# Mixing phase: the key and query turn through DRAM in one store and four loads each, with new tile layouts, a new home for the query tile, and a reordered Pool and PE schedule

A Trainium2 kernel in raw Bass, reviewed for correctness before it was run.

## The reference

~~~python
import jax, jax.numpy as jnp
from jax import lax
import numpy as np
D_MODEL = 2048
BATCH = 1
SEQ = 256
DEPTH = 1
N_HEADS = 16
HEAD_DIM = 128
ATTN_WIDTH = N_HEADS * HEAD_DIM
MOBA_BLOCK = 256
MOBA_TOPK = 3
Q_CHUNK = 64
CONV_WIDTH = 1024
CONV_KERNEL = 31
D_FF = 5632
LN_EPS = 1e-5
DN_ALPHA = (2 * DEPTH) ** 0.25
DN_BETA = (8 * DEPTH) ** -0.25
IN_SPLITS = [ATTN_WIDTH, ATTN_WIDTH, ATTN_WIDTH, 2 * CONV_WIDTH, D_MODEL, D_MODEL]
IN_COLS = sum(IN_SPLITS)
kernel_name = "moba_conformer_gated_hybrid_deepnorm"
def alibi_slopes():
    return jnp.asarray(np.array([2.0 ** (-8.0 * (h + 1) / N_HEADS) for h in range(N_HEADS)], dtype=np.float32))
def layer_norm(x, g, b):
    xf = x.astype(jnp.float32)
    mu = jnp.mean(xf, -1, keepdims=True)
    var = jnp.mean(jnp.square(xf - mu), -1, keepdims=True)
    return ((xf - mu) * lax.rsqrt(var + LN_EPS)).astype(x.dtype) * g + b
def swiglu(x, wg, wu, wd):
    return (jax.nn.silu(x @ wg) * (x @ wu)) @ wd
def moba_attention(q, k, v):
    B, H, S, Dh = q.shape
    L = MOBA_BLOCK
    nb = -(-S // L)
    pad = ((0, 0), (0, 0), (0, nb * L - S), (0, 0))
    kp = jnp.pad(k, pad)
    vp = jnp.pad(v, pad)
    k_blk = kp.reshape(B, H, nb, L, Dh)
    v_blk = vp.reshape(B, H, nb, L, Dh)
    k_mean = jnp.mean(k_blk.astype(jnp.float32), axis=3)
    q_blk = jnp.arange(S) // L
    gate = jnp.einsum('bhsd,bhnd->bhsn', q.astype(jnp.float32), k_mean)
    past = jnp.arange(nb)[None, :] < q_blk[:, None]
    gate = jnp.where(past, gate, -jnp.inf)
    n_sel = min(MOBA_TOPK, nb)
    _, sel_idx = lax.top_k(gate, n_sel)
    sel_valid = jnp.arange(n_sel)[None, :] < q_blk[:, None]
    scale = HEAD_DIM ** -0.5
    slopes = alibi_slopes()
    sl4 = slopes.reshape(1, H, 1, 1)
    sl5 = slopes.reshape(1, H, 1, 1, 1)
    bi = jnp.arange(B)[:, None, None, None]
    hi = jnp.arange(H)[None, :, None, None]
    def chunk(c):
        t0 = c * Q_CHUNK
        t = t0 + jnp.arange(Q_CHUNK)
        q_c = lax.dynamic_slice_in_dim(q, t0, Q_CHUNK, axis=2)
        idx_c = lax.dynamic_slice_in_dim(sel_idx, t0, Q_CHUNK, axis=2)
        val_c = lax.dynamic_slice_in_dim(sel_valid, t0, Q_CHUNK, axis=0)
        k_sel = k_blk[bi, hi, idx_c]
        v_sel = v_blk[bi, hi, idx_c]
        s_sel = idx_c[..., None] * L + jnp.arange(L)
        sc_sel = jnp.einsum('bhqd,bhqnld->bhqnl', q_c, k_sel).astype(jnp.float32) * scale
        sc_sel = sc_sel - sl5 * (t[:, None, None] - s_sel).astype(jnp.float32)
        sc_sel = jnp.where(val_c[:, :, None], sc_sel, -jnp.inf)
        own0 = (t0 // L) * L
        k_own = lax.dynamic_slice_in_dim(kp, own0, L, axis=2)
        v_own = lax.dynamic_slice_in_dim(vp, own0, L, axis=2)
        s_own = own0 + jnp.arange(L)
        sc_own = jnp.einsum('bhqd,bhld->bhql', q_c, k_own).astype(jnp.float32) * scale
        sc_own = sc_own - sl4 * (t[:, None] - s_own[None, :]).astype(jnp.float32)
        sc_own = jnp.where(s_own[None, :] <= t[:, None], sc_own, -jnp.inf)
        scores = jnp.concatenate([sc_sel.reshape(B, H, Q_CHUNK, n_sel * L), sc_own], axis=-1)
        p = jax.nn.softmax(scores, axis=-1)
        p_sel = p[..., :n_sel * L].reshape(B, H, Q_CHUNK, n_sel, L).astype(v.dtype)
        p_own = p[..., n_sel * L:].astype(v.dtype)
        return (jnp.einsum('bhqnl,bhqnld->bhqd', p_sel, v_sel)
                + jnp.einsum('bhql,bhld->bhqd', p_own, v_own))
    outs = lax.map(chunk, jnp.arange(S // Q_CHUNK))
    return outs.transpose(1, 2, 0, 3, 4).reshape(B, H, S, Dh)
def conformer_conv(u, w_dw, b_dw, ln_g, ln_b, w_pw2):
    a, g = jnp.split(u, 2, axis=-1)
    h = a * jax.nn.sigmoid(g)
    h = lax.conv_general_dilated(h, w_dw, window_strides=(1,), padding=[(CONV_KERNEL - 1, 0)],
                                 dimension_numbers=('NWC', 'WIO', 'NWC'),
                                 feature_group_count=CONV_WIDTH) + b_dw
    h = jax.nn.silu(layer_norm(h, ln_g, ln_b))
    return h @ w_pw2
def token_mixer(h, w_in, conv_dw, conv_db, conv_ln_g, conv_ln_b, w_conv_out, w_attn_out, w_out):
    B, S, _ = h.shape
    z = h @ w_in
    q, k, v, u, ga, gc = jnp.split(z, list(np.cumsum(IN_SPLITS)[:-1]), axis=-1)
    to_heads = lambda t: t.reshape(B, S, N_HEADS, HEAD_DIM).transpose(0, 2, 1, 3)
    o = moba_attention(to_heads(q), to_heads(k), to_heads(v))
    y_attn = o.transpose(0, 2, 1, 3).reshape(B, S, ATTN_WIDTH) @ w_attn_out
    y_conv = conformer_conv(u, conv_dw, conv_db, conv_ln_g, conv_ln_b, w_conv_out)
    merged = jax.nn.sigmoid(ga) * y_attn + jax.nn.sigmoid(gc) * y_conv
    return merged @ w_out
def setup_inputs(seed: int = 0) -> dict:
    key = jax.random.key(seed)
    ks = jax.random.split(key, 24)
    f32 = jnp.float32
    nrm = lambda k, shape, s: jax.random.normal(k, shape, f32) * s
    gain = lambda k, n: 1.0 + nrm(k, (DEPTH, n), 0.02)
    bias = lambda k, n: nrm(k, (DEPTH, n), 0.02)
    return {
        "x": jax.random.normal(ks[0], (BATCH, SEQ, D_MODEL), f32),
        "ln1_g": gain(ks[1], D_MODEL), "ln1_b": bias(ks[2], D_MODEL),
        "ffn1_wg": nrm(ks[3], (DEPTH, D_MODEL, D_FF), D_MODEL ** -0.5),
        "ffn1_wu": nrm(ks[4], (DEPTH, D_MODEL, D_FF), D_MODEL ** -0.5),
        "ffn1_wd": nrm(ks[5], (DEPTH, D_FF, D_MODEL), DN_BETA * D_FF ** -0.5),
        "w_in": nrm(ks[6], (DEPTH, D_MODEL, IN_COLS), D_MODEL ** -0.5),
        "conv_dw": nrm(ks[7], (DEPTH, CONV_KERNEL, 1, CONV_WIDTH), CONV_KERNEL ** -0.5),
        "conv_db": bias(ks[8], CONV_WIDTH),
        "conv_ln_g": gain(ks[9], CONV_WIDTH), "conv_ln_b": bias(ks[10], CONV_WIDTH),
        "w_conv_out": nrm(ks[11], (DEPTH, CONV_WIDTH, D_MODEL), DN_BETA * CONV_WIDTH ** -0.5),
        "w_attn_out": nrm(ks[12], (DEPTH, ATTN_WIDTH, D_MODEL), DN_BETA * ATTN_WIDTH ** -0.5),
        "w_out": nrm(ks[13], (DEPTH, D_MODEL, D_MODEL), DN_BETA * D_MODEL ** -0.5),
        "ln2_g": gain(ks[14], D_MODEL), "ln2_b": bias(ks[15], D_MODEL),
        "ffn2_wg": nrm(ks[16], (DEPTH, D_MODEL, D_FF), D_MODEL ** -0.5),
        "ffn2_wu": nrm(ks[17], (DEPTH, D_MODEL, D_FF), D_MODEL ** -0.5),
        "ffn2_wd": nrm(ks[18], (DEPTH, D_FF, D_MODEL), DN_BETA * D_FF ** -0.5),
        "ln3_g": gain(ks[19], D_MODEL), "ln3_b": bias(ks[20], D_MODEL),
    }
def reference(x, ln1_g, ln1_b, ffn1_wg, ffn1_wu, ffn1_wd, w_in, conv_dw, conv_db, conv_ln_g, conv_ln_b,
              w_conv_out, w_attn_out, w_out, ln2_g, ln2_b, ffn2_wg, ffn2_wu, ffn2_wd, ln3_g, ln3_b):
    h = x
    for l in range(DEPTH):
        h = layer_norm(DN_ALPHA * h + 0.5 * swiglu(h, ffn1_wg[l], ffn1_wu[l], ffn1_wd[l]), ln1_g[l], ln1_b[l])
        mix = token_mixer(h, w_in[l], conv_dw[l], conv_db[l], conv_ln_g[l], conv_ln_b[l],
                          w_conv_out[l], w_attn_out[l], w_out[l])
        h = layer_norm(DN_ALPHA * h + mix, ln2_g[l], ln2_b[l])
        h = layer_norm(DN_ALPHA * h + 0.5 * swiglu(h, ffn2_wg[l], ffn2_wu[l], ffn2_wd[l]), ln3_g[l], ln3_b[l])
    return h
_drawn_inputs = setup_inputs
def setup_inputs(seed=0):
    import zlib
    import numpy as np
    out = dict(_drawn_inputs(seed))
    spreads = {}
    factors = {'ln1_g': 2.681,
     'ln1_b': 2.69,
     'conv_db': 8.0,
     'conv_ln_g': 160.699,
     'conv_ln_b': 168.867,
     'ln2_g': 2.757,
     'ln2_b': 2.718,
     'ln3_g': 24.644,
     'ln3_b': 24.365}
    for name, (base, spread) in spreads.items():
        noise = np.random.default_rng([zlib.crc32(name.encode()), seed]).standard_normal(out[name].shape)
        drawn = base * np.exp(spread * noise) if base else spread * noise
        out[name] = __import__('jax').numpy.asarray(drawn.astype(out[name].dtype))
    for name, factor in factors.items():
        out[name] = (out[name] * factor).astype(out[name].dtype)
    return out
~~~

## The kernel before

This version passed the check below.

Parts that the change does not touch are left out, as marked.

~~~python
from contextlib import ExitStack
import numpy as np
import concourse.bass as bass
from concourse import mybir
F32 = mybir.dt.float32
F32R = mybir.dt.float32r
ACT = mybir.ActivationFunctionType
ALU = mybir.AluOpType
AX_X = mybir.AxisListType.X
P = 128
D = 2048
T = 256
TT = T // P
FF = 5632
H = 16
DH = 128
CC = 1024
TAPS = 31
PAD = TAPS - 1
EPS = 1e-5
ALPHA = 2.0 ** 0.25
SCALE = DH ** -0.5
COLS = 512
UK = 2
UNIT = UK * COLS
RAW = 4
SPLIT = 8
SPLIT0 = 2
GROUP = 4
KD = D // P
UD = KD // UK
KF = FF // P
UF = KF // UK
KC = CC // P
UC = KC // UK
NFF = FF // COLS
ND = D // COLS
BLK = COLS // P
HG = 4
NG = H // HG
NORM_ORDER = ((0, 0), (0, 1), (1, 0), (1, 1), (0, 2), (0, 3), (1, 2), (1, 3))
SC = 3 * P
STEP = 32
QD = P // STEP
GK = 4
GW = GK * COLS
SLOTS = 6
MIX_SLOTS = 8
RING = 4
PIECES = KD // GK
PLAIN = 8
A11, A21, A12, A22, S1, S2, S3, S4 = range(8)
BX, BY, BZ, BW = range(4)
PARTS = ((0, 0, 1), (0, 1, 2), (1, 0, 1), (1, 1, 2), (0, 2, 4), (1, 2, 4), (2, 0, 2), (2, 2, 4), (3, 0, 2), (3, 2, 4))
PARTED = 4
WARM = 10
FULL = ("P1a", "P1b", "D1", "D2", "P5a", "P5b", "P6a", "P3a", "P6b", "P3b", "P7a", "P7b", "D3", "P4a", "P2a", "P2b",
        "D4", "P4b")
FIRST = ("P1", "P5", "P2", "u1", "P6", "u3", "P7", "P3", "g1", "D3", "P4", "g3", "D4")
HALF_SOURCE = {"P1": "qa", "P5": "qa", "P6": "qa", "P4": "qa", "P7": "ra", "P3": "ua", "P2": "ga", "u1": "rb", "u3": "ub",
               "g1": "qb", "g3": "gb"}
FULL_LOADS = {"qa": "P4a", "qb": "P4b", "ra": "P7a", "D1": "D1", "ua": "P3a", "D2": "D2", "rb": "P7b", "ub": "P3b",
              "D3": "D3", "gb": "P2b", "ga": "P2a", "D4": "D4"}
FIRST_LOADS = {"qa": "P4", "ra": "P7", "ua": "P3", "ga": "u3", "rb": "u1", "ub": "u3", "qb": "g1", "D3": "D3", "gb": "g3",
               "D4": "D4"}
MIXING = ("P1a", "P1b", "Q1", "Q2", "P5a", "P5b", "P6a", "P3a", "P6b", "P3b", "P7a", "P7b", "Q3", "P4a", "P2a", "P2b",
          "P4b", "Q4")
MIXING_LOADS = {"qa": "P4a", "qb": "P4b", "ra": "P7a", "Q1": "Q1", "ua": "P3a", "Q2": "Q2", "rb": "P7b", "ub": "P3b",
                "Q3": "Q3", "ga": "P2a", "gb": "P2b", "Q4": "Q4"}
WEIGHTS = {"qa": ("g", 0), "qb": ("g", 1), "ga": ("g", 2), "gb": ("g", 3), "ra": ("u", 0), "rb": ("u", 1), "ua": ("u", 2),
           "ub": ("u", 3)}
FULL_SUMS = ("T1a", "T3a", "T2a", "T2b", "T4b")
HALF_SUMS = (("T1", "T2", "T4"), ("T1", "T3", "T2", "T4"))
MIXING_SUMS = ("T1a", "T3a", "T2a", "T2b")
Q_COL, K_COL, V_COL, U_COL, GA_COL, GC_COL = 0, D, 2 * D, 3 * D, 3 * D + 2 * CC, 4 * D + 2 * CC
CONV_CHUNKS = (U_COL + CC, U_COL, U_COL + CC + COLS, U_COL + COLS)
BLOCK_CHUNKS = tuple((Q_COL + g * COLS, K_COL + g * COLS, V_COL + g * COLS) for g in range(NG)) + (
    (GA_COL + 2 * COLS, GA_COL, GA_COL + COLS), (GA_COL + 3 * COLS, GC_COL, GC_COL + COLS))
BLOCKS = len(BLOCK_CHUNKS)
GATE_CHUNKS = (GC_COL + 2 * COLS, GC_COL + 3 * COLS)
GATES = len(GATE_CHUNKS)
LAST_COLS = (slice(0, 2 * COLS), slice(2 * COLS, 3 * COLS), slice(3 * COLS, D))
HEADS_AT = (3, 4, 5, 6)
HEAD_TAPS = (0, 0, 0, 0, 2, 2, 3, 3, 3, 3)
BLOCK_TAPS = ((3, 3, 1, 1, 3, 1, 1, 1, 1, 1), *([HEAD_TAPS] * NG), (1, 1, 2, 2, 1, 2, 2, 2, 2, 2))
TAIL = ((9, 0), (9, 1), (10, 0), (10, 1), (10, 2), (10, 3))
TAIL_SEEDS = ((0, 0), (0, 1), (1, 0), (1, 1), (2, 0), (3, 0), (2, 1), (3, 1))
# ... lines 88 to 95 left out
class Groups:
# ... lines 97 to 174 left out
    def slots(self):
# ... lines 176 to 180 left out
        for k in range(self.begin["end"][1]):
# ... lines 182 to 195 left out
            where.append(x)
            wait.append(free[x] if free[x] >= 0 else None)
            if mix <= k < ffn1 and x in new:
                new.remove(x)
# ... lines 200 to 238 left out
def segments():
    attn_out = Segment(None, UD, 1, ND)
    conv_out = Segment(attn_out, ND * UC, ND, 1)
    mix_out = Segment(conv_out, UD, 1, ND)
    return attn_out, conv_out, mix_out
def build(nc, stream, groups, xT, x, ln, conv_ln, conv_w, conv_b, consts, out):
    attn_out, conv_out, mix_out = segments()
    G = Groups()
    slot_of, slot_wait, slot_count = G.slots()
    NM, N1 = G.begin["mix"][0], G.begin[1][0]
    assert SPLIT0 == 2 * (N1 % RING)
    bounce = nc.dram_tensor("bounce", (TT, QD, STEP, QD, BLK, STEP), F32, kind="Internal").ap()
    k_bounce = nc.dram_tensor("k_bounce", (TT, QD, STEP, QD, BLK, STEP), F32, kind="Internal").ap()
    q_bounce = nc.dram_tensor("q_bounce", (TT, QD, STEP, QD, BLK, STEP), F32, kind="Internal").ap()
    kept = nc.dram_tensor("kept", (P, TT, D), F32, kind="Internal").ap()
    heads_out = nc.dram_tensor("heads_out", (NG, P, HG, T), F32, kind="Internal").ap()
    ctx = ExitStack()
    with ctx:
        base = -(-nc.sbuf_base // 64) * 64
        top = [base]
        def place(name, shape, dt=F32, at=None):
            size = 4 * int(np.prod(shape[1:]))
            if at is None:
                at = top[0]
                top[0] += -(-size // 32) * 32
            return nc.alloc_sbuf_tensor_at(name, shape, dt, offset=at)
# ... lines 265 to 292 left out
        c_sb = ffn("c_sb", [P, TT, COLS])
        h_sq = place("h_sq", [P, TT, QD, BLK, STEP], at=c_at)
        zeros = place("zeros", [P, COLS], F32R, at=c_at)
        assert at[0] <= hid_end
        act_at = top[0]
        act_sb = place("act_sb", [P, TT, COLS])
        h_in = place("h_in", [P, TT, QD, BLK, STEP], at=act_at)
        ident = place("ident", [P, P])
        mv = place("mv", [P, TT, 2])
        var_eps = place("var_eps", [P, TT, 1])
        rstd = place("rstd", [P, TT, 1])
        minus_half = place("minus_half", [P, 1])
        smax = place("smax", [P, 2 * HG])
        nmax = place("nmax", [P, 2 * HG])
        ssum = place("ssum", [P, 2 * HG])
        rsum = place("rsum", [P, 2 * HG])
        q_sq = [place("q_sq0", [P, QD, BLK, STEP])]
        assert top[0] <= nc.sbuf_usable_end, (top[0], nc.sbuf_usable_end)
        x_stage = place("x_stage", [P, KD, T], at=h_at)
        ln_gb = {0: place("ln1_gb", [P, 2, D], at=more_at)}
        ln_gb[2] = ln_gb[0]
        oT = place("oT", [P, H, T], at=h_at)
        oT_lo = place("oT_lo", [P, H, T], F32R, at=h_at)
        oT_hi = place("oT_hi", [P, H, T], F32R, at=more_at)
        at = [c_at - 4 * GW]
        def mix(name, shape, dt=F32):
            t = place(name, shape, dt, at=at[0])
            at[0] += 4 * int(np.prod(shape[1:]))
            return t
        vt = mix("vt", [P, TT, COLS])
        ch = mix("ch", [P, KC, PAD + T])
        alibi = mix("alibi", [P, SC + H])
        cw = mix("cw", [P, KC * TAPS + KC])
        stats = mix("stats", [P, TT, ND, 6])
        assert at[0] <= hid_end
        at = [res_at]
        qT = mix("qT", [P, HG, T])
        kT = mix("kT", [P, TT, QD, BLK, STEP])
        pr_at = at[0]
        pr = mix("pr", [P, HG, SC])
        cacc = mix("cacc", [P, 2, T])
        assert at[0] <= x_at
        o_sb = place("o_sb", [P, HG, T], at=res_at)
        pT = place("pT", [P, HG, SC], at=pr_at)
        k_sb = place("k_sb", [P, TT, COLS], at=pr_at)
        q_sq.append(place("q_sq1", [P, QD, BLK, STEP], at=pr_at + 4 * TT * COLS))
        gate_q = place("gate_q", [P, TT, COLS], at=res_at + 4 * HG * T)
        s_hi_at = x_at + 4 * S1 * 2 * GK * P
        s_lo_at = raw_F_at + 4 * S1 * 2 * GK * P
        sig_a = place("sig_a", [P, ND, TT, COLS], at=s_hi_at)
        sig_c = place("sig_c", [P, ND, TT, COLS], at=s_lo_at)
        ln_gb[1] = place("ln2_gb", [P, 2, D], at=s_hi_at)
        cT_hi = place("cT_hi", [P, KC, T], F32R, at=x_at)
        cT_lo = place("cT_lo", [P, KC, T], F32R, at=x_at + 4 * KC * T)
        ct = place("ct", [P, TT, CC], at=raw_F_at)
        cgb = place("cgb", [P, 2, CC], at=raw_F_at + 4 * TT * CC)
        acc = ctx.enter_context(nc.psum_tensor("acc", [P, 4, COLS], F32))
        tb = ctx.enter_context(nc.psum_tensor("tb", [P, 4, COLS], F32))
        def sem(name):
            return ctx.enter_context(nc.semaphore(name))
# ... lines 353 to 407 left out
        cgb_loaded = sem("cgb_loaded")
        alibi_loaded = sem("alibi_loaded")
        cw_loaded = sem("cw_loaded")
        half_ready = sem("half_ready")
        ln_step = sem("ln_step")
        var_ready = sem("var_ready")
        rstd_ready = sem("rstd_ready")
        ln_ready = sem("ln_ready")
        ch_ready = sem("ch_ready")
        conv_step = sem("conv_step")
        k_squared = sem("k_squared")
        q_squared = sem("q_squared")
        k_sent = [sem(f"k_sent{t}") for t in range(TT)]
        q_sent = [sem(f"q_sent{t}") for t in range(TT)]
        kT_loaded = sem("kT_loaded")
        q_loaded = sem("q_loaded")
        qT_ready = sem("qT_ready")
        s_ready = sem("s_ready")
        smax_ready = sem("smax_ready")
        exp_ready = sem("exp_ready")
        p_ready = sem("p_ready")
        pT_ready = sem("pT_ready")
        silu_ready = sem("silu_ready")
        gated = sem("gated")
        merged = sem("merged")
        stored = sem("stored")
# ... lines 434 to 439 left out
        b_heads = b_ln1 + 8
        b_convt = b_heads + NG
        b_merge = b_convt + 4
        b_ln2 = b_merge + 2 * ND
# ... lines 444 to 446 left out
        TH = HG + HG + 2
# ... lines 448 to 506 left out
        bank_sets = (acc, tb)
        def f32(ap):
            return ap.bitcast(F32)
        block = ctx.enter_context(nc.Block())
        @block.sync
        def _(sp):
# ... lines 513 to 522 left out
            def load_once(seg):
                for j in range(seg.n):
                    load(seg, 0, j)
            def load_gb(n, dst):
                for k in range(2):
                    sp.dma_start(dst[:, k], ln[2 * n + k:2 * n + k + 1].to_broadcast([P, D])).then_inc(gb_loaded, 16)
            def load_group(k):
                if slot_wait[k] is not None:
# ... lines 531 to 572 left out
            slot_free(KG, 5)
            sp.dma_start(alibi[:], consts[:, P:P + SC + H]).then_inc(alibi_loaded, 16)
            sp.dma_start(cw[:, 0:KC * TAPS], conv_w).then_inc(cw_loaded, 16)
            sp.dma_start(cw[:, KC * TAPS:], conv_b).then_inc(cw_loaded, 16)
# ... lines 577 to 579 left out
            slot_free(KG, 7)
            sp.wait_ge(o_stored, 16 * NG)
            for g in range(NG):
                sp.dma_start(oT[:, HG * g:HG * (g + 1)], heads_out[g]).then_inc(o_loaded, 16)
# ... lines 584 to 622 left out
        def _(act):
# ... lines 624 to 632 left out
            def tile_full(seg, i, c, last, t):
                if t == 0:
                    act.wait_ge(tile0_full, seg.chunk(i, c) + 1)
                else:
                    act.wait_ge(unit_used, seg.unit(i, last) + 1)
            def block_hi(dst, bank, filled):
                act.wait_ge(tr_full, filled)
                act.activation(dst, tb[:, bank].rearrange("p (b n) -> p b n", b=BLK), ACT.Copy).then_inc(lhs_hi, 1)
            def after_norm(t0, b0, ahead):
                def piece_hi(n):
                    t, p = NORM_ORDER[n]
                    block_hi(piece(p, t)[0], 2 * t + p % 2, t0 + n + 1)
                def keep_raw(n):
                    t, p = NORM_ORDER[n]
                    act.wait_ge(lhs_lo, b0 + n + 1)
                    act.activation(raw_F[:, (S2, S3)[t], GK * p:GK * (p + 1)],
                                   tb[:, 2 * t + p % 2].rearrange("p (b n) -> p b n", b=BLK), ACT.Copy).then_inc(s_raw, 1)
                ahead(0)
                piece_hi(0)
# ... lines 652 to 674 left out
            def silu(f, b):
# ... lines 676 to 678 left out
                for t in range(TT):
                    act.activation(act_sb[:, t], bank_sets[b % 2][:, t if b == 0 else (BY, BX)[t]], ACT.Silu).then_inc(gated_ffn, 1)
            def hidden_hi(f, b):
                for t in range(TT):
                    act.wait_ge(hid_in[t], 16 * QD * (trips(f, b) + 1))
                    act.activation(by_step(hT_hi, b, t), h_in[:, t], ACT.Copy).then_inc(h_hi, 1)
            def factors_hi(f):
# ... lines 686 to 722 left out
            def empty(f, b, name):
                j, c = rows_of(b)[name]
                act.wait_ge(g_used, G.at[f, b, name] + 1)
                for t, bank in enumerate(row_banks(b, name)):
                    act.activation(res[:, t, c * COLS:(c + 1) * COLS], bank, ACT.Copy).then_inc(emptied, 1)
            def fork(f, b, dst, src, behind):
                act.wait_ge(g_used, G.at[f, b, behind] + 1)
                act.activation(dst, src, ACT.Copy).then_inc(forked, 1)
            def save(f, b, t, behind):
                act.wait_ge(hid_out[t], 16 * trips(f, b))
                fork(f, b, c_sb[:, t], bank_sets[b % 2][:, BX], behind)
            def first_block(f):
                b = 1
                X, Y, Z, W = (tb[:, bank] for bank in (BX, BY, BZ, BW))
# ... lines 737 to 762 left out
            def full_block(f, b):
                X, Y, Z, W = (bank_sets[b % 2][:, bank] for bank in (BX, BY, BZ, BW))
# ... lines 765 to 800 left out
            def silu_last(f, t):
                b = NFF - 1
                act.wait_ge(g_used, G.at[f, b, ("P2b", "P4b")[t]] + 1)
                act.wait_ge(h_lo, TT * ups(f, b))
                act.activation(act_sb[:, t], bank_sets[b % 2][:, (BY, BX)[t]], ACT.Silu).then_inc(gated_ffn, 1)
            def hidden_hi_last(f):
                for t in range(TT):
# ... lines 808 to 876 left out
            def conv_block(n):
                for t in range(TT):
                    act.wait_ge(tr_full, t_conv + 2 * n + t + 1)
                    act.activation(ch[:, BLK * n:BLK * (n + 1), PAD + t * P:PAD + (t + 1) * P],
                                   tb[:, t].rearrange("p (b n) -> p b n", b=BLK), ACT.Copy).then_inc(ch_ready, 1)
            def conv_gate(n):
                act.wait_ge(g_used, conv_used(2 * n))
                for t in range(TT):
                    act.activation(act_sb[:, t], acc[:, t], ACT.Sigmoid).then_inc(acc_out[0], 1)
            def keys_out(g, t):
                act.wait_ge(g_used, mix_used(g, ("P2b", "P4b")[t]))
                act.activation(k_sb[:, t], acc[:, (BY, BX)[t]], ACT.Copy if g < NG else ACT.Sigmoid).then_inc(k_out, 1)
            def queries_out(g):
                act.wait_ge(g_used, mix_used(g, "Q4"))
                if g < NG:
                    act.wait_ge(v_out, 2 * g + 2)
                for t in range(TT):
                    if g < NG:
                        act.activation(act_sb[:, t], tb[:, 2 + t], ACT.Copy).then_inc(q_out, 1)
                    else:
                        act.activation(gate_q[:, t], tb[:, 2 + t], ACT.Sigmoid).then_inc(q_out, 1)
            def queries_turned(g):
                act.wait_ge(q_loaded, 16 * TT * QD * (g + 1))
                if g:
                    act.wait_ge(o_stored, 16 * g)
                for t in range(TT):
                    act.activation(qT[:, :, t * P:(t + 1) * P].rearrange("p b (a n) -> p a b n", a=QD), q_sq[t][:],
                                   ACT.Copy).then_inc(qT_ready, 1)
            def exponents(g, pair):
                act.wait_ge(smax_ready, 3 * g + 3)
                for h in (2 * pair, 2 * pair + 1):
                    for q, cols in enumerate((slice(0, P), slice(P, SC))):
                        n = HG * q + h
                        act.activation(pr[:, h, cols], pr[:, h, cols], ACT.Exp, bias=nmax[:, n:n + 1], scale=SCALE,
                                       accum_out=ssum[:, n:n + 1]).then_inc(exp_ready, 1)
            def weights_turned(g, pair):
                for h in (2 * pair, 2 * pair + 1):
                    act.wait_ge(tr_full, turned(g) + HG + h + 1)
                    act.activation(pT[:, h], tb[:, h % 2, 0:SC], ACT.Copy).then_inc(pT_ready, 1)
            def heads_done(g, pair):
                act.wait_ge(tr_full, turned(g) + 2 * HG + pair + 1)
                act.activation(o_sb[:, 2 * pair:2 * pair + 2], tb[:, pair].rearrange("p (h n) -> p h n", h=2),
                               ACT.Copy).then_inc(o_ready, 1)
            def save_value(g, t, behind):
                fork("mix", g, act_sb[:, t], acc[:, BX], behind)
            def mixing_block(g):
                f = "mix"
                heads = 0 < g <= NG
                split_loaded(f, g, "P1a", "qa")
                if g:
# ... lines 927 to 956 left out
                else:
                    act.wait_ge(t3a_ready, 16 * (g - NG + 1))
                    split(f, g, "P7a", "ra")
                if heads:
# ... lines 961 to 982 left out
            def gate_out(c):
                act.wait_ge(g_used, gate_used(c))
                for t in range(TT):
                    act.activation(gate_rows_of(c)[:, t], acc[:, 2 * gate_pair(c) + t],
                                   ACT.Sigmoid).then_inc(acc_out[gate_pair(c)], 1)
            def pair_out(dst, bank, used, ready):
                act.wait_ge(g_used, used)
                act.activation(dst, bank, ACT.Sigmoid).then_inc(ready, 1)
            def heads_hi(g):
                act.wait_ge(o_loaded, 16 * NG)
                four = slice(HG * g, HG * (g + 1))
                act.activation(oT_hi[:, four], oT[:, four], ACT.Copy).then_inc(lhs_hi, 1)
# ... lines 995 to 1066 left out
        def _(dve):
# ... lines 1068 to 1075 left out
            def tile_full(seg, i, c, last, t):
                if t == 0:
                    dve.wait_ge(tile0_full, seg.chunk(i, c) + 1)
                else:
                    dve.wait_ge(unit_used, seg.unit(i, last) + 1)
            def block_lo(dst, hi_part, bank, done):
                dve.wait_ge(lhs_hi, done)
                dve.tensor_tensor(dst, tb[:, bank].rearrange("p (b n) -> p b n", b=BLK), f32(hi_part),
# ... lines 1084 to 1102 left out
            def gate_rows(f, b, between=None):
# ... lines 1104 to 1116 left out
                for t in range(TT):
                    dve.wait_ge(multiplied, TT * ups(f, b) + TT)
                    dve.transpose(h_sq[:, t].rearrange("p c b n -> p b c n"),
                                  act_sb[:, t].rearrange("p (b c n) -> p b c n", b=BLK, c=QD)).then_inc(squared, 1)
            def up_rows(f, b, t):
                bank, n = ((BZ, 2), (BW, 3))[t]
# ... lines 1123 to 1308 left out
            last_cols = slice((ND - 1) * COLS, D)
            def norm(n, b0, ahead, last_rows, dst):
                gb = ln_gb[n]
                def piece_lo(m):
# ... lines 1313 to 1432 left out
            def conv_value(c):
                dve.wait_ge(g_used, conv_used(2 * c + 1))
                for t in range(TT):
                    dve.wait_ge(acc_out[0], 2 * c + t + 1)
                    dve.tensor_tensor(act_sb[:, t], act_sb[:, t], acc[:, 2 + t], ALU.mult).then_inc(acc_out[1], 1)
            def taps(count):
                for m in range(taps_done[0], min(taps_done[0] + count, KC * TAPS)):
# ... lines 1440 to 1455 left out
            def biased_scores(g, pair):
                for h in (2 * pair, 2 * pair + 1):
                    dve.wait_ge(tr_full, turned(g) + h + 1)
                    dve.scalar_tensor_tensor(out=pr[:, h], in0=alibi[:, 0:SC],
                                             scalar=alibi[:, SC + HG * g + h:SC + HG * g + h + 1],
                                             in1=tb[:, h % 2, 0:SC], op0=ALU.mult, op1=ALU.add).then_inc(s_ready, 1)
            def maxima(g):
                dve.wait_ge(s_ready, HG * g + HG)
                dve.tensor_reduce(smax[:, 0:HG], pr[:, :, 0:P], AX_X, ALU.max).then_inc(smax_ready, 1)
                dve.tensor_reduce(smax[:, HG:2 * HG], pr[:, :, P:SC], AX_X, ALU.max).then_inc(smax_ready, 1)
                dve.wait_ge(smax_ready, 3 * g + 2)
                dve.tensor_scalar(nmax[:], smax[:], -SCALE, None, ALU.mult).then_inc(smax_ready, 1)
            def normalised(g):
# ... lines 1469 to 1471 left out
                for h in range(HG):
                    for q, cols in enumerate((slice(0, P), slice(P, SC))):
                        n = HG * q + h
                        dve.tensor_scalar(pr[:, h, cols], pr[:, h, cols], rsum[:, n:n + 1], None,
                                          ALU.mult).then_inc(p_ready, 1)
            def values(g):
                if 0 < g <= NG:
                    dve.wait_ge(tr_full, turned(g))
                for t in range(TT):
                    bank, n, behind = ((BZ, 2, "P3b"), (BW, 3, "P5b"))[t]
                    dve.wait_ge(forked, forks("mix", g, n))
                    dve.wait_ge(g_used, mix_used(g, behind))
                    if g > NG:
                        dve.wait_ge(g_used, mix_used(g, "P7b"))
                    dve.tensor_tensor(vt[:, t] if g <= NG else sig_c[:, 1, t], acc[:, bank], act_sb[:, t],
                                      ALU.subtract).then_inc(v_out, 1)
            def square(dst, src, squared_one):
                dve.transpose(dst.rearrange("p c b n -> p b c n"),
                              src.rearrange("p (b c n) -> p b c n", b=BLK, c=QD)).then_inc(squared_one, 1)
            def keys_squared(g):
                for t in range(TT):
                    dve.wait_ge(k_out, 2 * g + t + 1)
                    square(kT[:, t], k_sb[:, t], k_squared)
            def queries_squared(g):
                for t in range(TT):
                    dve.wait_ge(q_out, 2 * g + t + 1)
                    square(q_sq[t][:], act_sb[:, t], q_squared)
            def mixing_block(g):
                f = "mix"
                qa, qb, ra, ua, ub = (source(f, g, name) for name in ("qa", "qb", "ra", "ua", "ub"))
                counts = BLOCK_TAPS[g]
                heads = 0 < g <= NG
                lo_group(f, g, "P1a", "qa")
                lo_group(f, g, "P1b", "qb")
                if heads:
                    keys_squared(g - 1)
                split_done(f, g, "P1a")
                load_done(f, g, "ra")
                add(qa, qa, ra)
# ... lines 1511 to 1586 left out
            for g in range(PIECES * GATES):
                lo_gate(g)
                taps(6 if g - 1 in HEADS_AT else 8)
                if g - 1 in HEADS_AT:
# ... lines 1591 to 1593 left out
                    dve.tensor_tensor(oT_lo[:, four], oT[:, four], f32(oT_hi[:, four]),
                                      ALU.subtract).then_inc(lhs_lo, 1)
            def attn_rows(i, tiles=range(TT)):
                for t in tiles:
                    tile_full(attn_out, i - 1, 0, UD - 1, t)
# ... lines 1599 to 1711 left out
        def _(pool):
            nc.gpsimd.memset(minus_half[:], -0.5).then_inc(half_ready, 1)
            pool.wait_ge(half_ready, 1)
            def hidden_out(f, b):
                for t in range(TT):
                    pool.wait_ge(squared, TT * trips(f, b) + t + 1)
                    pool.dma_start(bounce[t].rearrange("a p c b n -> (a p) (c b n)"),
                                 h_sq[:, t].rearrange("p c b n -> p (c b n)")).then_inc(hid_out[t], 16)
            def hidden_in(f, b):
                for t in range(TT):
                    pool.wait_ge(hid_out[t], 16 * (trips(f, b) + 1))
                    for c in range(QD):
                        pool.dma_start(h_in[STEP * c:STEP * (c + 1), t].rearrange("p a b n -> p a (b n)"),
# ... lines 1725 to 1729 left out
            def round_trips(f):
                for b in range(NFF - 1):
                    if is_full(b + 1):
                        pool.wait_ge(g_lo_ready, lo_count(G.at[f, b + 1, "P1b"]))
                        add_from_hbm(f, b + 1, "qb", "rb", t1b_ready)
                    hidden_out(f, b)
                    hidden_in(f, b)
                    if is_full(b + 1):
                        k = G.load_at[f, b + 1, "rb"]
                        pool.wait_ge(g_loaded[slot_of[k]], 16 * (slot_count[k] - sum(slot_of[h] == slot_of[k] for h in range(PARTED))))
                        add_from_hbm(f, b + 1, "rb", "ub", t3b_ready)
                        pool.wait_ge(g_lo_ready, lo_count(G.at[f, b + 1, "P6a"]))
                        add_from_hbm(f, b + 1, "qa", "ga", t4a_ready)
            def power(n):
                pool.wait_ge(var_ready, n + 1)
                nc.gpsimd.tensor_tensor(rstd[:, n % TT], var_eps[:, n % TT], minus_half[:],
                                        ALU.pow).then_inc(rstd_ready, 1)
            def keep_rows():
                for n, (t, p) in enumerate(NORM_ORDER):
                    cols = slice(p * COLS, (p + 1) * COLS)
                    pool.wait_ge(ln_ready, n + 1)
                    pool.dma_start(kept[:, t, cols], res[:, t, cols]).then_inc(kept_out, 16)
            def store_heads(g):
                pool.wait_ge(o_ready, 2 * g + 2)
                pool.dma_start(heads_out[g], o_sb[:]).then_inc(o_stored, 16)
            def squares_out(g, squared_one, squares, dram, sent):
                for t in range(TT):
                    pool.wait_ge(squared_one, 2 * g + t + 1)
                    pool.dma_start(dram[t].rearrange("a p c b n -> (a p) (c b n)"),
                                   squares[t].rearrange("p c b n -> p (c b n)")).then_inc(sent[t], 16)
            def heads_in(g, sent, dst, dram, loaded_all):
                for t in range(TT):
                    pool.wait_ge(sent[t], 16 * (g + 1))
                    for c in range(QD):
                        pool.dma_start(dst[t][STEP * c:STEP * (c + 1)].rearrange("p a b n -> p a (b n)"),
                                       dram[t, :, :, c].rearrange("a p b n -> p a (b n)")).then_inc(loaded_all, 16)
            def mixing_sums(g):
                f = "mix"
                pool.wait_ge(g_lo_ready, lo_count(G.at[f, g, "P1b"]))
                add_from_hbm(f, g, "qb", "rb", t1b_ready)
                if 0 < g <= NG:
                    squares_out(g - 1, k_squared, [kT[:, t] for t in range(TT)], k_bounce, k_sent)
                    squares_out(g - 1, q_squared, [tile[:] for tile in q_sq], q_bounce, q_sent)
                    heads_in(g - 1, k_sent, [kT[:, t] for t in range(TT)], k_bounce, kT_loaded)
                    heads_in(g - 1, q_sent, [tile[:] for tile in q_sq], q_bounce, q_loaded)
                k = G.load_at[f, g, "rb"]
                pool.wait_ge(g_loaded[slot_of[k]], 16 * (slot_count[k] - sum(slot_of[h] == slot_of[k] for h in range(PARTED))))
                add_from_hbm(f, g, "rb", "ub", t3b_ready)
                if g >= NG:
                    pool.wait_ge(t_ready, G.sum_no[f, g, "T1a"])
                    add_from_hbm(f, g, "ra", "ua", t3a_ready)
                pool.wait_ge(g_lo_ready, lo_count(G.at[f, g, "P6a"]))
                add_from_hbm(f, g, "qa", "ga", t4a_ready)
                pool.wait_ge(g_lo_ready, lo_count(G.at[f, g, "P6b"]))
                add_from_hbm(f, g, "qb", "gb", t4b_ready)
            pool.wait_ge(t_ready, G.sum_no[0, 1, "T1"])
            add_from_hbm(0, 1, "ra", "ua", t3_first)
            round_trips(0)
# ... lines 1788 to 1790 left out
            for g in range(BLOCKS):
                mixing_sums(g)
                if 0 < g <= NG:
                    store_heads(g - 1)
            for n in range(2, 6):
# ... lines 1796 to 1800 left out
        def _(pe):
# ... lines 1802 to 1956 left out
            def first_block(f):
                b = 1
                X, Y, Z, W = (tb[:, bank] for bank in (BX, BY, BZ, BW))
# ... lines 1960 to 1975 left out
            def full_block(f, b):
                X, Y, Z, W = (bank_sets[b % 2][:, bank] for bank in (BX, BY, BZ, BW))
# ... lines 1978 to 2007 left out
            def tail(f, behind):
# ... lines 2009 to 2022 left out
                for t in range(TT):
                    for c in range(ND):
# ... lines 2025 to 2028 left out
                        if t == 1 and c == ND - 1 and behind:
                            behind[0]()
                            down_tile(m + c, tail_bank(c, t), b, t, False, True, {1: behind[1]}).then_inc(g_used, 1)
                        else:
                            down_tile(m + c, tail_bank(c, t), b, t, False, True).then_inc(g_used if t else rows_full, 1)
            def fill(bank):
                return pe.matmul(bank, xF_hi[:, 0, 0], xF_hi[:, 0, 0:GK].rearrange("p k n -> p (k n)"), start=True, stop=True,
# ... lines 2036 to 2063 left out
                needed = [(0, 0), (2, 0), (0, 1), (2, 1), (4, 0), (6, 0), (4, 1), (6, 1)]
                return after, {at: wait_lhs(b0 + n + 1) for n, at in enumerate(needed)}
            def first_turn():
                pe.wait_ge(ident_loaded, 16)
                turn_piece(0, 0, b_ln1)
            ffn(0, {}, {}, (first_turn, lambda: turn_piece(1, 0, b_ln1)))
            def turn_conv(n):
                for t in range(TT):
                    pe.wait_ge(acc_out[1], 2 * n + t + 1)
                    if n == 1:
                        pe.wait_ge(ch_ready, t + 1)
                    turn_act(t, t)
            def tokens(h, tiles):
                return kT[:, 0:tiles, :, h].rearrange("p t a n -> p (t a) n")
            def scores(g, pair):
                if pair:
                    pe.wait_ge(s_ready, HG * g + 2)
                else:
                    pe.wait_ge(kT_loaded, 16 * TT * QD * (g + 1))
                    pe.wait_ge(qT_ready, TT * (g + 1))
                    if g:
                        pe.wait_ge(o_ready, 2 * g)
                    else:
                        pe.wait_ge(ch_ready, 4)
                for h in (2 * pair, 2 * pair + 1):
                    pe.matmul(tb[:, h % 2, 0:P], qT[:, h, 0:P], tokens(h, 1), start=True, stop=True)
                    pe.matmul(tb[:, h % 2, P:SC], qT[:, h, P:T], tokens(h, 2), start=True,
                              stop=True).then_inc(tr_full, 1)
            def turn_p(g, pair):
                pe.wait_ge(p_ready, (2 * HG + 1) * g + 1 + 4 * (pair + 1))
                pe.wait_ge(pT_ready if pair else s_ready, HG * g + (2 if pair else HG))
                for h in (2 * pair, 2 * pair + 1):
                    turn(h % 2, [pr[:, h, n * P:(n + 1) * P] for n in range(3)])
            def outputs(g, pair):
                pe.wait_ge(pT_ready, HG * g + 3 + pair)
                pe.wait_ge(v_out, 2 * g + 2)
                for h in (2 * pair, 2 * pair + 1):
                    o = tb[:, pair, (h % 2) * T:(h % 2 + 1) * T]
                    cols = slice(h * DH, (h + 1) * DH)
                    pe.matmul(o, vt[:, 0, cols], pT[:, h, 0:T], start=True, stop=False)
                    mm = pe.matmul(o[:, P:T], vt[:, 1, cols], pT[:, h, T:SC], start=False, stop=True)
                mm.then_inc(tr_full, 1)
            def query_group(g, p):
                plain_piece(G.at["mix", g, f"Q{p + 1}"], (tb[:, 2], tb[:, 3]), p)
            def mixing_block(g):
                f = "mix"
                heads = 0 < g <= NG
                X, Y, Z, W = (acc[:, bank] for bank in (BX, BY, BZ, BW))
                if g:
                    pe.wait_ge(k_out, 2 * g)
                else:
                    pe.wait_ge(acc_out[0], 4)
                product_group(f, g, "P1a", X, A11, 0, begin=True)
                product_group(f, g, "P1b", X, A11, 1)
                if g:
                    pe.wait_ge(q_out, 2 * g)
                else:
                    turn_conv(1)
                query_group(g, 0)
                query_group(g, 1)
                if g:
                    pe.wait_ge(v_out, 2 * g)
                else:
                    pe.wait_ge(acc_out[1], 4)
                product_group(f, g, "P5a", W, S1, 0, begin=True)
                if heads:
                    scores(g - 1, 0)
                product_group(f, g, "P5b", W, S1, 1)
                wait_fork(f, g, 0)
                product_group(f, g, "P6a", X, S2, 0)
                if heads:
                    scores(g - 1, 1)
                wait_fork(f, g, 1)
                product_group(f, g, "P3a", Z, S4, 0)
                product_group(f, g, "P6b", X, S2, 1)
                product_group(f, g, "P3b", Z, S4, 1)
                wait_fork(f, g, 2)
                product_group(f, g, "P7a", X, S3, 0)
                product_group(f, g, "P7b", X, S3, 1)
                if heads:
# ... lines 2144 to 2177 left out
            def turn_conv_out(half):
                pe.wait_ge(conv_step, BLK * TAPS * (half + 1) + 2)
                pe.wait_ge(q_out, 2 * BLOCKS)
                pe.wait_ge(o_ready, 2 * NG)
                for t in range(TT):
                    turn(2 * t + half, [ch[:, BLK * half + n, PAD + t * P:PAD + (t + 1) * P] for n in range(BLK)])
# ... lines 2184 to 2232 left out
def kernel(**inputs):
# ... lines 2234 to 2249 left out
    args = [nc.dram_tensor(f"in_{n}", a.shape, mybir.dt.from_np(a.dtype), kind="ExternalInput").ap()
            for n, a in arrays.items()]
    out = nc.dram_tensor("out_0", (T, D), F32, kind="ExternalOutput").ap()
# ... lines 2253 to 2256 left out
~~~

## The change

The round trip that turns each group's keys and queries into head-major form issues one DMA per token tile on the way out and eight on the way back. Placing the token-tile axis inside the quadrant axis lets one store and four loads carry both tiles, in 1 KiB runs instead of 512 B. The query tile becomes one buffer that reuses the space of `k_sb`, and the separate `q_sq0` goes away. The key store is issued before the `qb` sum, the key load no longer waits behind the query store, and the first pair of score matmuls moves behind `P5b` to give the loads more time.

~~~diff
--- before.py
+++ after.py
@@ -247,10 +247,10 @@
     slot_of, slot_wait, slot_count = G.slots()
     NM, N1 = G.begin["mix"][0], G.begin[1][0]
     assert SPLIT0 == 2 * (N1 % RING)
     bounce = nc.dram_tensor("bounce", (TT, QD, STEP, QD, BLK, STEP), F32, kind="Internal").ap()
-    k_bounce = nc.dram_tensor("k_bounce", (TT, QD, STEP, QD, BLK, STEP), F32, kind="Internal").ap()
-    q_bounce = nc.dram_tensor("q_bounce", (TT, QD, STEP, QD, BLK, STEP), F32, kind="Internal").ap()
+    k_bounce = nc.dram_tensor("k_bounce", (QD, STEP, QD, TT, BLK, STEP), F32, kind="Internal").ap()
+    q_bounce = nc.dram_tensor("q_bounce", (QD, STEP, QD, TT, BLK, STEP), F32, kind="Internal").ap()
     kept = nc.dram_tensor("kept", (P, TT, D), F32, kind="Internal").ap()
     heads_out = nc.dram_tensor("heads_out", (NG, P, HG, T), F32, kind="Internal").ap()
     ctx = ExitStack()
     with ctx:
@@ -305,9 +305,8 @@
         smax = place("smax", [P, 2 * HG])
         nmax = place("nmax", [P, 2 * HG])
         ssum = place("ssum", [P, 2 * HG])
         rsum = place("rsum", [P, 2 * HG])
-        q_sq = [place("q_sq0", [P, QD, BLK, STEP])]
         assert top[0] <= nc.sbuf_usable_end, (top[0], nc.sbuf_usable_end)
         x_stage = place("x_stage", [P, KD, T], at=h_at)
         ln_gb = {0: place("ln1_gb", [P, 2, D], at=more_at)}
         ln_gb[2] = ln_gb[0]
@@ -326,17 +325,17 @@
         stats = mix("stats", [P, TT, ND, 6])
         assert at[0] <= hid_end
         at = [res_at]
         qT = mix("qT", [P, HG, T])
-        kT = mix("kT", [P, TT, QD, BLK, STEP])
+        kT = mix("kT", [P, QD, TT, BLK, STEP])
         pr_at = at[0]
         pr = mix("pr", [P, HG, SC])
         cacc = mix("cacc", [P, 2, T])
         assert at[0] <= x_at
         o_sb = place("o_sb", [P, HG, T], at=res_at)
         pT = place("pT", [P, HG, SC], at=pr_at)
         k_sb = place("k_sb", [P, TT, COLS], at=pr_at)
-        q_sq.append(place("q_sq1", [P, QD, BLK, STEP], at=pr_at + 4 * TT * COLS))
+        q_sq = place("q_sq", [P, QD, TT, BLK, STEP], at=pr_at)
         gate_q = place("gate_q", [P, TT, COLS], at=res_at + 4 * HG * T)
         s_hi_at = x_at + 4 * S1 * 2 * GK * P
         s_lo_at = raw_F_at + 4 * S1 * 2 * GK * P
         sig_a = place("sig_a", [P, ND, TT, COLS], at=s_hi_at)
@@ -416,10 +415,10 @@
         ch_ready = sem("ch_ready")
         conv_step = sem("conv_step")
         k_squared = sem("k_squared")
         q_squared = sem("q_squared")
-        k_sent = [sem(f"k_sent{t}") for t in range(TT)]
-        q_sent = [sem(f"q_sent{t}") for t in range(TT)]
+        k_sent = sem("k_sent")
+        q_sent = sem("q_sent")
         kT_loaded = sem("kT_loaded")
         q_loaded = sem("q_loaded")
         qT_ready = sem("qT_ready")
         s_ready = sem("s_ready")
@@ -895,13 +894,13 @@
                         act.activation(act_sb[:, t], tb[:, 2 + t], ACT.Copy).then_inc(q_out, 1)
                     else:
                         act.activation(gate_q[:, t], tb[:, 2 + t], ACT.Sigmoid).then_inc(q_out, 1)
             def queries_turned(g):
-                act.wait_ge(q_loaded, 16 * TT * QD * (g + 1))
+                act.wait_ge(q_loaded, 16 * QD * (g + 1))
                 if g:
                     act.wait_ge(o_stored, 16 * g)
                 for t in range(TT):
-                    act.activation(qT[:, :, t * P:(t + 1) * P].rearrange("p b (a n) -> p a b n", a=QD), q_sq[t][:],
+                    act.activation(qT[:, :, t * P:(t + 1) * P].rearrange("p b (a n) -> p a b n", a=QD), q_sq[:, :, t],
                                    ACT.Copy).then_inc(qT_ready, 1)
             def exponents(g, pair):
                 act.wait_ge(smax_ready, 3 * g + 3)
                 for h in (2 * pair, 2 * pair + 1):
@@ -1490,13 +1489,13 @@
                               src.rearrange("p (b c n) -> p b c n", b=BLK, c=QD)).then_inc(squared_one, 1)
             def keys_squared(g):
                 for t in range(TT):
                     dve.wait_ge(k_out, 2 * g + t + 1)
-                    square(kT[:, t], k_sb[:, t], k_squared)
+                    square(kT[:, :, t], k_sb[:, t], k_squared)
             def queries_squared(g):
                 for t in range(TT):
                     dve.wait_ge(q_out, 2 * g + t + 1)
-                    square(q_sq[t][:], act_sb[:, t], q_squared)
+                    square(q_sq[:, :, t], act_sb[:, t], q_squared)
             def mixing_block(g):
                 f = "mix"
                 qa, qb, ra, ua, ub = (source(f, g, name) for name in ("qa", "qb", "ra", "ua", "ub"))
                 counts = BLOCK_TAPS[g]
@@ -1752,27 +1751,26 @@
             def store_heads(g):
                 pool.wait_ge(o_ready, 2 * g + 2)
                 pool.dma_start(heads_out[g], o_sb[:]).then_inc(o_stored, 16)
             def squares_out(g, squared_one, squares, dram, sent):
-                for t in range(TT):
-                    pool.wait_ge(squared_one, 2 * g + t + 1)
-                    pool.dma_start(dram[t].rearrange("a p c b n -> (a p) (c b n)"),
-                                   squares[t].rearrange("p c b n -> p (c b n)")).then_inc(sent[t], 16)
+                pool.wait_ge(squared_one, TT * (g + 1))
+                pool.dma_start(dram.rearrange("a p c t b n -> (a p) (c t b n)"),
+                               squares.rearrange("p c t b n -> p (c t b n)")).then_inc(sent, 16)
             def heads_in(g, sent, dst, dram, loaded_all):
-                for t in range(TT):
-                    pool.wait_ge(sent[t], 16 * (g + 1))
-                    for c in range(QD):
-                        pool.dma_start(dst[t][STEP * c:STEP * (c + 1)].rearrange("p a b n -> p a (b n)"),
-                                       dram[t, :, :, c].rearrange("a p b n -> p a (b n)")).then_inc(loaded_all, 16)
+                pool.wait_ge(sent, 16 * (g + 1))
+                for c in range(QD):
+                    pool.dma_start(dst[STEP * c:STEP * (c + 1)].rearrange("p a t b n -> p a (t b n)"),
+                                   dram[:, :, c].rearrange("a p t b n -> p a (t b n)")).then_inc(loaded_all, 16)
             def mixing_sums(g):
                 f = "mix"
+                if 0 < g <= NG:
+                    squares_out(g - 1, k_squared, kT[:], k_bounce, k_sent)
                 pool.wait_ge(g_lo_ready, lo_count(G.at[f, g, "P1b"]))
                 add_from_hbm(f, g, "qb", "rb", t1b_ready)
                 if 0 < g <= NG:
-                    squares_out(g - 1, k_squared, [kT[:, t] for t in range(TT)], k_bounce, k_sent)
-                    squares_out(g - 1, q_squared, [tile[:] for tile in q_sq], q_bounce, q_sent)
-                    heads_in(g - 1, k_sent, [kT[:, t] for t in range(TT)], k_bounce, kT_loaded)
-                    heads_in(g - 1, q_sent, [tile[:] for tile in q_sq], q_bounce, q_loaded)
+                    heads_in(g - 1, k_sent, kT[:], k_bounce, kT_loaded)
+                    squares_out(g - 1, q_squared, q_sq[:], q_bounce, q_sent)
+                    heads_in(g - 1, q_sent, q_sq[:], q_bounce, q_loaded)
                 k = G.load_at[f, g, "rb"]
                 pool.wait_ge(g_loaded[slot_of[k]], 16 * (slot_count[k] - sum(slot_of[h] == slot_of[k] for h in range(PARTED))))
                 add_from_hbm(f, g, "rb", "ub", t3b_ready)
                 if g >= NG:
@@ -2072,23 +2070,22 @@
                     pe.wait_ge(acc_out[1], 2 * n + t + 1)
                     if n == 1:
                         pe.wait_ge(ch_ready, t + 1)
                     turn_act(t, t)
-            def tokens(h, tiles):
-                return kT[:, 0:tiles, :, h].rearrange("p t a n -> p (t a) n")
             def scores(g, pair):
                 if pair:
                     pe.wait_ge(s_ready, HG * g + 2)
                 else:
-                    pe.wait_ge(kT_loaded, 16 * TT * QD * (g + 1))
+                    pe.wait_ge(kT_loaded, 16 * QD * (g + 1))
                     pe.wait_ge(qT_ready, TT * (g + 1))
                     if g:
                         pe.wait_ge(o_ready, 2 * g)
                     else:
                         pe.wait_ge(ch_ready, 4)
                 for h in (2 * pair, 2 * pair + 1):
-                    pe.matmul(tb[:, h % 2, 0:P], qT[:, h, 0:P], tokens(h, 1), start=True, stop=True)
-                    pe.matmul(tb[:, h % 2, P:SC], qT[:, h, P:T], tokens(h, 2), start=True,
+                    pe.matmul(tb[:, h % 2, 0:P], qT[:, h, 0:P], kT[:, :, 0, h], start=True, stop=True)
+                    pe.matmul(tb[:, h % 2, P:2 * P], qT[:, h, P:T], kT[:, :, 0, h], start=True, stop=True)
+                    pe.matmul(tb[:, h % 2, 2 * P:SC], qT[:, h, P:T], kT[:, :, 1, h], start=True,
                               stop=True).then_inc(tr_full, 1)
             def turn_p(g, pair):
                 pe.wait_ge(p_ready, (2 * HG + 1) * g + 1 + 4 * (pair + 1))
                 pe.wait_ge(pT_ready if pair else s_ready, HG * g + (2 if pair else HG))
@@ -2125,11 +2122,11 @@
                     pe.wait_ge(v_out, 2 * g)
                 else:
                     pe.wait_ge(acc_out[1], 4)
                 product_group(f, g, "P5a", W, S1, 0, begin=True)
+                product_group(f, g, "P5b", W, S1, 1)
                 if heads:
                     scores(g - 1, 0)
-                product_group(f, g, "P5b", W, S1, 1)
                 wait_fork(f, g, 0)
                 product_group(f, g, "P6a", X, S2, 0)
                 if heads:
                     scores(g - 1, 1)
~~~

## The check

The check is the build for the chip, then a run in the instruction-level simulator with its race detector on. The run must end, and the outputs must be finite and agree with the reference within bounds. The ways it can end:

A. it passes
B. a data race: two accesses to the same memory (SBUF, PSUM or DRAM) that nothing orders, a PSUM bank conflict among them
C. a semaphore race: a wait that different increments can meet, or an increment or clear that is not ordered with a wait and can change what the wait sees
D. deadlock or hang: instructions wait on each other for ever, whether the build finds the cycle, the simulator stops, or the run times out
E. NaN or inf turns up in an output or on the way
F. wrong values: finite, but they differ from the reference by more than the check allows
G. a read of memory that was never written or still holds another tile's data, or an access out of bounds
H. the build refuses the kernel: no space, an operand or instruction that the hardware rules do not allow, or a check of the builder such as low-precision accumulation
I. the chip stops the program with an error

## The review, before the run

**Query tile placement (most risk).** `q_sq` is 4·2·4·32 floats, 4096 B per partition, at `pr_at`. That is exactly the range of `k_sb` and lies inside `pr` (6144 B), so `cacc` is not touched.
- Earlier users of the range (`pr`, `pT`) were already ordered before ACT's `keys_out`. `keys_squared` waits `k_out` for both tiles, so `queries_squared` inherits that order if it follows on DVE.
- `keys_squared(g - 1)` stands right after the `P1b` lo group. The call of `queries_squared` is not shown. Placed before that group it would make DVE wait for `Q4` and starve PE, so it almost certainly follows.
- What remains is a write after a read on one in-order engine. The Trainium skill's VectorE page warns of same-engine read-after-write, which is a different case. A strict detector might still object if no wait lies between the two.
- Afterwards ACT reads `q_sq` and raises `qT_ready`. `scores` waits `TT * (g + 1)` on it, and `biased_scores` writes `pr` only after `tr_full`. This is safe.

**Layout.** The transpose leaves partition 32a+i, free (c, t, b, j), holding token 32a+j and dim 32c+i. The store keeps that as `a p c t b n`. The load `dram[:, :, c]` to partitions 32c..32c+31 gives dim on partitions and free (a, t, b, n). So `kT[:, :, t, h]` is `[128, 4, 32]` in token order, and `q_sq[:, :, t]` matches the `p a b n` view of `qT`. DMA shapes agree: `[128, 1024]` out, `[32, 4, 256]` in.

**Counts.**
- `sent` gains 16 per group, and the wait is `16 * (g + 1)`.
- Each `loaded_all` gains 4·16 per group. PE and ACT wait `16 * QD * (g + 1)`: 64, 128, 192, 256.
- `k_squared` and `q_squared` gain 2 per group, and Pool waits `TT * (g + 1)`. No partial DMA count is trusted.

**Buffers used again.** `heads_in` overwrites `kT` or `q_sq` only after `sent`, so the store has finished reading. The next write of `k_bounce` waits `k_squared`, which follows `k_out`, then PE's `P2b`/`P4b`, then `scores`, then `kT_loaded`. The next write of `q_bounce` runs back through `q_out`, `Q4`, `qT_ready` and `q_loaded`. DVE's next write of `kT` has the same chain behind PE's reads.

**Pool order.** Pool now waits `k_squared` before the `qb` sum. `keys_squared` comes straight after the lo groups of `P1a` and `P1b` and needs only `k_out`, which belongs to the preceding block. It does not need `t1b_ready`, so no cycle forms. Loading keys before waiting for `q_squared` removes a wait.

**PE order.** `P5b` now precedes `scores(g - 1, 0)`. A hang needs an engine that waits for those scores before preparing `P5b`.
- ACT's exponents need all four scores. The second pair already came after `P5b`, so ACT cannot be the one.
- DVE would have to run `biased_scores(g - 1, 0)` before the lo part of `P5b`. Those lines are hidden, but that order would have stalled the old PE program right after the scores. It is unlikely.

**Scores in PSUM.** Three matmuls fill columns 0–127, 128–255 and 256–383 of one bank, all with `start=True`. The Trainium skill's PSUM page says such a start clears written-bits and not data. The columns are disjoint and nothing accumulates; the old code did the same with two. `tr_full` still rises once per head, on the last matmul. Pair 1 still waits `s_ready` before reusing the banks.

**Build and numerics.** SBUF use falls by 2 KiB and two semaphores go. The `[P, 4, 32]` moving operand into a flat output was already accepted. The products are the same fp32 dot products.

Least trust: the shared range of `k_sb` and `q_sq`, resting on DVE order, and next to it the hidden DVE order around `P5b`.

A 80%, B 7%, C 1%, D 6%, E 1%, F 3%, G 1%, H 1%, I 0%.

Forecast: A.

## The result

The version failed with a data race.

~~~text
RaceCondition: Single-core race (core 0)
WRITE(q_sq_99) without proper synchronization with prior op READ(k_sb_98) which is DVE instruction #484, but this WRITE is only synchronized with DVE instructions through #482.
Prior Instruction I-5192 : DVE StreamTranspose wait:S[k_out]>=1 out=[dt.float32@kT_93_set:[[1024, 128], [32, 4], [256, 4], [1, 32]]] in=[dt.float32@k_sb_98_set:[[1024, 128], [1, 512]]]  update:S[k_squared]++1
Current Instruction I-5201 : DVE StreamTranspose wait:S[q_out]>=1 out=[dt.float32@q_sq_99_set:[[1024, 128], [32, 4], [256, 4], [1, 32]]] in=[dt.float32@act_sb_71_set:[[1024, 128], [1, 512]]]  update:S[q_squared]++1
~~~

## The repair

A later version passed the same check. Against the failing version:

~~~diff
--- before.py
+++ after.py
@@ -1486,18 +1486,19 @@
                                       ALU.subtract).then_inc(v_out, 1)
             def square(dst, src, squared_one):
                 dve.transpose(dst.rearrange("p c b n -> p b c n"),
                               src.rearrange("p (b c n) -> p b c n", b=BLK, c=QD)).then_inc(squared_one, 1)
             def keys_squared(g):
                 for t in range(TT):
                     dve.wait_ge(k_out, 2 * g + t + 1)
                     square(kT[:, :, t], k_sb[:, t], k_squared)
             def queries_squared(g):
+                dve.wait_ge(k_squared, TT * (g + 1))
                 for t in range(TT):
                     dve.wait_ge(q_out, 2 * g + t + 1)
                     square(q_sq[:, :, t], act_sb[:, t], q_squared)
             def mixing_block(g):
                 f = "mix"
                 qa, qb, ra, ua, ub = (source(f, g, name) for name in ("qa", "qb", "ra", "ua", "ub"))
                 counts = BLOCK_TAPS[g]
                 heads = 0 < g <= NG
                 lo_group(f, g, "P1a", "qa")
~~~

## Why

The fault is a write after a read on one engine, created by the new placement `q_sq = place("q_sq", [P, QD, TT, BLK, STEP], at=pr_at)`. `k_sb` also starts at `pr_at`. Both tiles hold 1024 floats (4096 B) per partition, so they share every byte.

Before the change there was no such overlap. `q_sq0` had its own space. `q_sq1` stood at `pr_at + 4 * TT * COLS`, which is 4096 B on, just past the end of `k_sb`.

The two instructions in the message are identified by their waits. `keys_squared` waits `k_out` for `2 * g + t + 1`, and `S[k_out]>=1` gives g = 0, t = 0. `queries_squared` waits `q_out` by the same formula, so `S[q_out]>=1` also gives g = 0, t = 0.

The prior instruction reads `k_sb[:, 0]`, which is floats 0–511 of the range. The current one writes `q_sq[:, :, 0]`. Its printed pattern has 4 steps of 256, each covering 128 floats: 0–127, 256–383, 512–639 and 768–895. The first two runs lie inside the bytes being read. The last two lie in `k_sb[:, 1]`, which the second key transpose reads.

Nothing orders that write after the read. The only wait in `queries_squared` is on `q_out`. ACT raises `q_out` in `queries_out` after `g_used` for `Q4` and after `v_out`. For group 0 these are counts from mixing block 0. The key transposes of group 0 come later on DVE, in the block where `heads` first holds, after that block's `P1a` and `P1b` lo groups.

So `q_out` says nothing about `k_squared`. The key transpose does raise `k_squared`, but in the printed code only Pool waits for it, in `squares_out`. The tool states the gap: the read is DVE instruction #484, and the write is known to follow DVE instructions only through #482. Program order on DVE does not count as completion for the detector.

The repair adds one line at the head of `queries_squared`: `dve.wait_ge(k_squared, TT * (g + 1))`. Only `keys_squared` raises `k_squared` in the printed code, twice per group. The count 2(g + 1) is therefore reached when both key transposes of group g have finished, and with them both reads of `k_sb`. The line stands before the loop, so it guards both query writes in every group.

The line is a real ordering on the completion of the reads and does not mute the check. Both increments come from earlier DVE instructions, so the wait cannot close a cycle. The whole diff is this one line.

The other parts of the change are untouched in the version that passed. These are the new axis order, the single stores, the four loads, the earlier key store on Pool, the key load ahead of the query store, `P5b` ahead of the first scores, and the split score matmul. None of them has to do with the fault.

The placement and the wait are the same for every group, so nothing printed orders the later groups either. The report is for the first. The evidence does not show which earlier wait brought DVE's known progress to #482. A placement of `q_sq` off `k_sb` would also remove the conflict if the space allows it; not run.

## On a chip

Harm on the chip is not shown. The Trainium skill's VectorE page measures stale data for a same-engine read after a write with no wait between, and nothing shown measures a later write overtaking an earlier read. By that page's account of the drain, the next operation normally does not start until the pipe empties, but the same page says that one that is not held starts earlier, so safety is not shown either.

## The review in hindsight

The review found the exact place, named it least trusted, and still forecast A. The step that went wrong is the weight given to two remarks that are true in themselves: "What remains is a write after a read on one in-order engine" and "A strict detector might still object if no wait lies between the two." The review treated the engine's order as probably enough and left the condition about a wait open.

The printed code pointed strongly to the answer, though the DVE lines between the two calls are not printed. `queries_squared` waits only on `q_out`, and `queries_out` on ACT waits only on `g_used` and `v_out` counts of the preceding block, while `keys_squared(g - 1)` stands in the next. No printed line on DVE waits for `k_squared`.

The kernel's habit was a further sign. `maxima` waits on `s_ready` and `smax_ready`, both raised by DVE itself (there for reads after writes), and the old offset `pr_at + 4 * TT * COLS` kept the query tile clear of `k_sb`. Giving B 7% did not fit a suspicion that was still open.

The checks of layout, counts and Pool order agree with the repaired run.

## What to carry to other kernels

When a tile is moved onto the bytes of another, list every reader and writer of the old tile and find the semaphore wait that puts each one before every write of the new tile that touches its bytes. Do this even when reader and writer both sit on DVE, because there the race detector takes completion from a wait or an explicit drain and not from program order. A wait on the new data's producer does not cover the old data's reader on another engine than the producer's, unless the producer itself was ordered after that reader. If the reader already raises a count, check for a wait on that count, at the value its last read reaches, ahead of the write; here one such wait was the whole difference between the version that failed and the one that passed.
